# A change to a kernel

A Trainium2 kernel in Tile for eight cores. Each change is traced through the code before it is run; then its result is given, and at the end why.

## The inputs

From the reference program:

~~~python
D_MODEL = 1024
BATCH = 1
SEQ = 1024
DEPTH = 1
CHUNK = 64
BLOCK_Q = 128
SB_HEADS = 8
SB_HEAD_DIM = 64
SB_WIDTH = SB_HEADS * SB_HEAD_DIM
DIFF_HEADS = 4
DIFF_HEAD_DIM = 64
DIFF_WIDTH = DIFF_HEADS * 2 * DIFF_HEAD_DIM
REL_BUCKETS = 32
REL_MAX_DIST = 128
D_FF = 4 * D_MODEL
N_BRANCHES = 2
IN_COLS = 3 * SB_WIDTH + 3 * DIFF_WIDTH + N_BRANCHES * D_MODEL
NORM_EPS = 1e-6
kernel_name = "hybrid_stickbreak_diffattn_block"
_drawn_inputs = setup_float32
def setup_float32(seed: int = 0) -> dict:
    key = jax.random.key(0)
    ks = jax.random.split(key, 20)
    f32 = jnp.float32
    def w(k, shape, fan_in):
        return jax.random.normal(k, shape, f32) * (fan_in ** -0.5)
    def gain(k, shape):
        return 1.0 + 0.02 * jax.random.normal(k, shape, f32)
    return {
        "x": jax.random.normal(ks[0], (BATCH, SEQ, D_MODEL), f32),
        "w_in": w(ks[1], (DEPTH, D_MODEL, IN_COLS), D_MODEL),
        "w_sb_out": w(ks[2], (DEPTH, SB_WIDTH, D_MODEL), SB_WIDTH),
        "w_diff_out": w(ks[3], (DEPTH, DIFF_WIDTH, D_MODEL), DIFF_WIDTH),
        "w_o": w(ks[4], (DEPTH, D_MODEL, D_MODEL), D_MODEL),
        "lambda_q1": 0.1 * jax.random.normal(ks[5], (DEPTH, DIFF_HEAD_DIM), f32),
        "lambda_k1": 0.1 * jax.random.normal(ks[6], (DEPTH, DIFF_HEAD_DIM), f32),
        "lambda_q2": 0.1 * jax.random.normal(ks[7], (DEPTH, DIFF_HEAD_DIM), f32),
        "lambda_k2": 0.1 * jax.random.normal(ks[8], (DEPTH, DIFF_HEAD_DIM), f32),
        "w_subln": gain(ks[9], (DEPTH, 2 * DIFF_HEAD_DIM)),
        "rel_bias": 0.5 * jax.random.normal(ks[10], (REL_BUCKETS, DIFF_HEADS), f32),
        "g_pre_mix": gain(ks[11], (DEPTH, D_MODEL)),
        "g_post_mix": gain(ks[12], (DEPTH, D_MODEL)),
        "g_pre_mlp": gain(ks[13], (DEPTH, D_MODEL)),
        "g_post_mlp": gain(ks[14], (DEPTH, D_MODEL)),
        "w_up": w(ks[15], (DEPTH, D_MODEL, D_FF), D_MODEL),
        "w_down": w(ks[16], (DEPTH, D_FF, D_MODEL), D_FF),
    }
def setup_float32(seed=0):
    import zlib
    import numpy as np
    out = dict(_drawn_inputs(seed))
    spreads = {}
    factors = {'lambda_q1': 64.0,
     'w_subln': 4.401,
     'g_post_mix': 10.551,
     'g_pre_mlp': 12.679,
     'g_post_mlp': 18.233}
    for name, (base, spread) in spreads.items():
        noise = np.random.default_rng([zlib.crc32(name.encode()), seed]).standard_normal(out[name].shape)
        drawn = base * np.exp(spread * noise) if base else spread * noise
        out[name] = __import__('jax').numpy.asarray(drawn.astype(out[name].dtype))
    for name, factor in factors.items():
        out[name] = (out[name] * factor).astype(out[name].dtype)
    return out
def setup_inputs():
    return {k: jnp.asarray(v).astype(jnp.bfloat16) for k, v in setup_float32(0).items()}
~~~

## The kernel

This version passes the check below.

~~~python
import contextlib
import concourse.bass as bass
import concourse.tile as tile
from concourse import mybir
from concourse.libnrt import PhysicalAddress
from concourse.replica_groups import get_dma_mask_from_physical, logical_to_physical_core_id
F32 = mybir.dt.float32
BF = mybir.dt.bfloat16
AF = mybir.ActivationFunctionType
OP = mybir.AluOpType
AX = mybir.AxisListType
POOL = mybir.EngineType.Pool
ALL = [list(range(8))]
EPS = 1e-6
STARTS = [0, 1, 2, 3, 4, 5, 6, 7, 8, 12, 16, 23, 32, 46, 64, 91]
def input_shard_spec():
    return {
        "rel_bias": (None, ("core_a", "core_b")),
        "w_up": (None, None, "hbm"),
        "w_down": (None, "hbm", None),
    }
def route(arm, rank):
    phys = logical_to_physical_core_id(int(arm.logical) - int(arm.logical) % 8 + rank)
    pa = PhysicalAddress.from_phys(phys)
    mask = get_dma_mask_from_physical(arm.pa.phys, phys)
    return dict(pid=pa.pnc, routing_id=pa.rid, dma_engine_mask=mask), bin(mask).count("1")
def kernel(tc, ins, outs):
    nc = tc.nc
    out = outs[0]
    x = ins["x"]
    w_in = ins["w_in"]
    pid = nc.partition_id()
    pe, act, dve, pool = nc.tensor, nc.scalar, nc.vector, nc.gpsimd
    act.preload_act_table_set("natural_log_exp_and_others")
    st = contextlib.ExitStack()
    with st:
        cst = st.enter_context(tc.sbuf_pool(name="cst", bufs=1))
        sm = st.enter_context(tc.sbuf_pool(name="sm", bufs=2))
        early = contextlib.ExitStack()
        wk = early.enter_context(tc.sbuf_pool(name="wk", bufs=2))
        ps = st.enter_context(tc.psum_pool(name="ps", bufs=1))
        dram = st.enter_context(tc.tile_pool(name="dram", bufs=1, space=bass.MemoryType.DRAM))
        def big(name, shape=(128, 1024)):
            return ps.tile(list(shape), F32, name=name, tag="big", bufs=2)
        def bank(shape, dt, name):
            return ps.tile(shape, dt, name=name, tag="bank", bufs=3)
        ident = cst.tile([128, 128], BF, name="ident")
        pool.memset(ident[:], 1.0)
        pool.affine_select(ident[:], ident[:], pattern=[[1, 128]], compare_op=OP.is_equal, fill=0.0, base=0, channel_multiplier=-1)
        nhalf = cst.tile([128, 4], F32, name="nhalf")
        pool.memset(nhalf[:], -0.5)
        xts = {t: wk.tile([128, 1024], BF, name="xt", bufs=8) for t in range(7, -1, -1)}
        def load_x(t):
            nc.sync.dma_start(out=xts[t][:], in_=x[0, 128 * t:128 * t + 128, :])
        wA = cst.tile([128, 8, 128], BF, name="wA")
        wB = cst.tile([128, 8, 128], BF, name="wB")
        wV = cst.tile([128, 8, 192], BF, name="wV")
        def wcols(off, n):
            return w_in[0, :, bass.ds(off, n)].rearrange("(k p) n -> p k n", p=128)
        gcol = cst.tile([17, 128], BF, name="gcol")
        nc.scalar.dma_start(out=gcol[0:8, :], in_=ins["g_pre_mix"][0, :].rearrange("(k p) -> k p", p=128))
        load_x(7)
        nc.scalar.dma_start(out=gcol[8:16, :], in_=ins["g_pre_mlp"][0, :].rearrange("(k p) -> k p", p=128))
        nc.scalar.dma_start(out=gcol[16:17, :], in_=ins["w_subln"][0:1, :])
        load_x(6)
        nc.sync.dma_start(out=wA[:, :, 0:64], in_=wcols(pid * 64, 64))
        nc.sync.dma_start(out=wA[:, :, 64:128], in_=wcols(pid * 64 + 1536, 64))
        nc.sync.dma_start(out=wB[:, :, 0:64], in_=wcols(pid * 64 + 512, 64))
        nc.sync.dma_start(out=wB[:, :, 64:128], in_=wcols(pid * 64 + 2048, 64))
        load_x(5)
        nc.sync.dma_start(out=wV[:, :, 0:64], in_=wcols(pid * 64 + 1024, 64))
        load_x(4)
        nc.sync.dma_start(out=wV[:, :, 64:192], in_=wcols((pid // 2) * 128 + 2560, 128))
        for t in range(3, -1, -1):
            load_x(t)
        tab0 = cst.tile([1, 32], BF, name="tab0")
        nc.sync.dma_start(out=tab0[:], in_=ins["rel_bias"][:, 0:1].rearrange("b o -> o b"))
        lams = []
        for n in ("lambda_q1", "lambda_k1", "lambda_q2", "lambda_k2"):
            lt = cst.tile([128, 64], BF, name="l_" + n)
            nc.sync.dma_start(out=lt[:], in_=ins[n][0:1, :].to_broadcast([128, 64]))
            lams.append(lt)
        wsb = cst.tile([128, 4, 1024], BF, name="wsb")
        wG = cst.tile([128, 8, 2048], BF, name="wG", tag="wG")
        wdf = cst.tile([128, 4, 1024], BF, name="wdf")
        wo = cst.tile([128, 8, 1024], BF, name="wo")
        wup = cst.tile([128, 8, 2048], BF, name="wup")
        xown = cst.tile([128, 1024], BF, name="xown")
        gpostB = cst.tile([128, 1024], BF, name="gpostB")
        gpmB = cst.tile([128, 1024], BF, name="gpmB")
        for k in range(8):
            nc.sync.dma_start(out=wG[:, k, :], in_=w_in[0, 128 * k:128 * k + 128, 3072:5120])
        nc.sync.dma_start(out=wsb[:], in_=ins["w_sb_out"][0].rearrange("(k p) n -> p k n", p=128))
        nc.sync.dma_start(out=wdf[:], in_=ins["w_diff_out"][0].rearrange("(k p) n -> p k n", p=128))
        for k in range(2):
            nc.sync.dma_start(out=wo[:, 4 * k:4 * k + 4, :], in_=ins["w_o"][0, 512 * k:512 * k + 512, :].rearrange("(k p) n -> p k n", p=128))
        nc.sync.dma_start(out=xown[:], in_=x[0, bass.ds(pid * 128, 128), :])
        nc.sync.dma_start(out=gpostB[:], in_=ins["g_post_mix"][0:1, :].to_broadcast([128, 1024]))
        for k in range(8):
            nc.sync.dma_start(out=wup[:, k, :], in_=ins["w_up"][0, 128 * k:128 * k + 128, :])
        nc.sync.dma_start(out=gpmB[:], in_=ins["g_post_mlp"][0:1, :].to_broadcast([128, 1024]))
        gps = bank([128, 32], BF, "gps")
        pe.transpose(gps[:, 0:17], gcol[:], ident[0:17, 0:17])
        gT = cst.tile([128, 17], BF, name="gT")
        dve.tensor_copy(gT[:], gps[:, 0:17])
        subw = cst.tile([128, 1], F32, name="subw")
        dve.tensor_scalar(subw[:], gT[:, 16:17], 0.4, None, OP.mult)
        ntri = cst.tile([128, 128], BF, name="ntri")
        pool.memset(ntri[:], -1.0)
        pool.affine_select(ntri[:], ntri[:], pattern=[[-1, 128]], compare_op=OP.is_ge, fill=0.0, base=0, channel_multiplier=1)
        nones = cst.tile([128, 128], BF, name="nones")
        pool.memset(nones[:], -1.0)
        cap = cst.tile([128, 128], BF, name="cap")
        pool.memset(cap[:], 3.0e38)
        pool.affine_select(cap[:], cap[:], pattern=[[1, 128]], compare_op=OP.is_gt, fill=0.0, base=0, channel_multiplier=-1)
        hT = wk.tile([128, 8, 1024], BF, name="hT", bufs=1)
        qT = cst.tile([128, 1024], BF, name="qT")
        kT = cst.tile([128, 1024], BF, name="kT")
        V = cst.tile([128, 8, 192], BF, name="V")
        lcum = cst.tile([128, 1024], BF, name="lcum")
        dve.memset(lcum[:], 0.0)
        yps = ps.tile([128, 8, 64], F32, name="yps", tag="acc", bufs=1)
        def rms_rstd(ss, n, name):
            r = sm.tile([128, 1], F32, name=name)
            pool.tensor_scalar(r[:], ss, 1.0 / n, EPS, OP.mult, OP.add)
            pool.tensor_tensor(r[:], r[:], nhalf[:, 0:1], OP.pow)
            return r
        def norm_transpose(t):
            xt = xts[t]
            ss = sm.tile([128, 1], F32, name="ss")
            junk = wk.tile([128, 1024], BF, name="junk")
            act.activation(junk[:], xt[:], AF.Square, accum_out=ss[:])
            r = rms_rstd(ss[:], 1024, "rstd")
            xn = wk.tile([128, 1024], BF, name="xn")
            dve.tensor_scalar(xn[:], xt[:], r[:], None, OP.mult)
            pt = bank([128, 8, 128], BF, "pt")
            for k in range(8):
                pe.transpose(pt[:, k, :], xn[:, 128 * k:128 * k + 128], ident[:])
            dve.tensor_tensor(hT[:, :, 128 * t:128 * t + 128], pt[:], gT[:, 0:8].unsqueeze(2).to_broadcast([128, 8, 128]), OP.mult)
        def project(c0):
            pab = bank([128, 512], F32, "pab")
            for k in range(8):
                pe.matmul(pab[:, 0:256], lhsT=wA[:, k, :], rhs=hT[:, k, c0:c0 + 256], start=(k == 0), stop=(k == 7))
            for k in range(8):
                pe.matmul(pab[:, 256:512], lhsT=wB[:, k, :], rhs=hT[:, k, c0:c0 + 256], start=(k == 0), stop=(k == 7))
            act.activation(qT[:, c0:c0 + 256], pab[:, 0:256], AF.Copy, scale=0.125)
            act.activation(kT[:, c0:c0 + 256], pab[:, 256:512], AF.Copy)
            pv = bank([128, 2, 192], F32, "pv")
            for u in range(2):
                for k in range(8):
                    pe.matmul(pv[:, u, :], lhsT=hT[:, k, c0 + 128 * u:c0 + 128 * u + 128], rhs=wV[:, k, :], start=(k == 0), stop=(k == 7))
            t = c0 // 128
            act.activation(V[:, t:t + 2, :], pv[:], AF.Copy)
        last = {}
        def stick(j):
            n = 1024 - 128 * j
            z = big("z")
            chunks = [(a, min(a + 512, n)) for a in range(0, n, 512)]
            for a, b in chunks:
                pe.matmul(z[:, a:b], lhsT=kT[0:64, 128 * j:128 * j + 128], rhs=qT[0:64, 128 * j + a:128 * j + b], start=True, stop=True)
            e = wk.tile([128, 1024], F32, name="e")
            act.activation(e[:, :n], z[:, :n], AF.Exp)
            last["ln"] = act.activation(e[:, :n], e[:, :n], AF.Ln, bias=1.0)
            L = wk.tile([128, 1024], BF, name="L")
            dve.scalar_tensor_tensor(L[:, :n], z[:, :n], 20.0, e[:, :n], OP.max, OP.min)
            dve.tensor_tensor(L[:, 0:128], L[:, 0:128], cap[:], OP.min)
            for a, b in chunks:
                pe.matmul(z[:, a:b], lhsT=ntri[:], rhs=L[:, a:b], start=False, stop=True, skip_group_check=True)
                if j < 7:
                    pe.matmul(z[:, a:b], lhsT=nones[:], rhs=lcum[:, 128 * j + a:128 * j + b], start=False, stop=True, skip_group_check=True)
            if j > 0:
                dve.tensor_tensor(lcum[:, 128 * j:1024], lcum[:, 128 * j:1024], L[:, :n], OP.add)
            w = wk.tile([128, 1024], BF, name="w")
            act.activation(w[:, :n], z[:, :n], AF.Exp)
            dve.tensor_tensor(w[:, 0:128], w[:, 0:128], cap[:], OP.min)
            for t in range(j, 8):
                pe.matmul(yps[:, t, :], lhsT=w[:, 128 * (t - j):128 * (t - j) + 128], rhs=V[:, j, 0:64], start=(j == 7 and t == 7), stop=(j == 0), skip_group_check=True)
        for p in range(3, -1, -1):
            norm_transpose(2 * p + 1)
            norm_transpose(2 * p)
            project(256 * p)
            stick(2 * p + 1)
            stick(2 * p)
        hown = cst.tile([128, 8, 128], BF, name="hown")
        dve.tensor_copy(hown[:], hT[:, :, bass.ds(pid * 128, 128)])
        tab = cst.tile([1, 32], F32, name="tab")
        tabf = cst.tile([1, 32], F32, name="tabf")
        pool.tensor_copy(tabf[:], tab0[:])
        pool.tensor_scalar(tab[:], tabf[:], tabf[0:1, 15:16], None, OP.subtract)
        gvec = cst.tile([1, 384], BF, name="gvec")
        pool.memset(gvec[:], 0.0)
        for b in range(16):
            lo = STARTS[b]
            hi = STARTS[b + 1] - 1 if b < 15 else 255
            if b < 15:
                pool.tensor_copy(gvec[0:1, 255 - hi:255 - lo + 1], tab[0:1, b:b + 1].to_broadcast([1, hi - lo + 1]))
            lo2, hi2 = max(lo, 1), min(hi, 63)
            if hi2 >= lo2:
                pool.tensor_copy(gvec[0:1, 255 + lo2:255 + hi2 + 1], tab[0:1, 16 + b:17 + b].to_broadcast([1, hi2 - lo2 + 1]))
        gd = dram.tile([1, 384], BF, name="gd")
        nc.gpsimd.dma_start(out=gd[:], in_=gvec[:])
        brev = cst.tile([128, 256], BF, name="brev")
        gap = gd[:]
        nc.gpsimd.dma_start(out=brev[:], in_=bass.AP(gap.tensor, gap.offset, [[1, 128], [1, 256]]))
        pool.memset(brev[64:128, 192:256], -1.0e30)
        jrev = cst.tile([128, 128], BF, name="jrev")
        pool.memset(jrev[:], 1.0)
        pool.affine_select(jrev[:], jrev[:], pattern=[[1, 128]], compare_op=OP.is_equal, fill=0.0, base=-127, channel_multiplier=1)
        ysend = cst.tile([128, 8, 64], BF, name="ysend")
        dve.tensor_copy(ysend[:], yps[:])
        yrecv = cst.tile([128, 8, 64], BF, name="yrecv")
        with tc.collective(replica_groups=ALL, shared_outs=[yrecv[:]], sems=1, stream="a") as cc:
            (sem,) = cc.sems
            inc = cc.remote_dma_broadcast_einops(yrecv[:], ysend[:], remote_sem=sem, rearrange="R p S f -> S p R f")
            cc.wait_inc(sem, inc, acquire=[yrecv[:]])
        dsend = cst.tile([128, 8, 128], BF, name="dsend")
        for t in range(7, -1, -1):
            nk = 128 * (t + 1)
            s = big("s")
            for a in range(0, nk, 512):
                b = min(a + 512, nk)
                pe.matmul(s[:, a:b], lhsT=qT[64:128, 128 * t:128 * t + 128], rhs=kT[64:128, a:b], start=True, stop=True)
            for o in range(2):
                kt = t - 1 + o
                if kt >= 0:
                    pe.matmul(s[:, 128 * kt:128 * kt + 128], lhsT=jrev[:], rhs=brev[:, 128 * o:128 * o + 128], start=False, stop=True, skip_group_check=True)
            nm = sm.tile([128, 1], F32, name="nm")
            dve.tensor_reduce(nm[:], s[:, :nk], AX.X, OP.max, negate=True)
            P = wk.tile([128, 1024], BF, name="P")
            l = sm.tile([128, 1], F32, name="l")
            act.activation(P[:, :nk], s[:, :nk], AF.Exp, bias=nm[:], accum_out=l[:])
            rl = sm.tile([128, 1], F32, name="rl")
            dve.reciprocal(rl[:], l[:])
            tp = bank([128, 8, 128], BF, "tp")
            for j in range(t + 1):
                pe.transpose(tp[:, j, :], P[:, 128 * j:128 * j + 128], ident[:])
            PT = wk.tile([128, 8, 128], BF, name="PT")
            dve.tensor_copy(PT[:, 0:t + 1, :], tp[:, 0:t + 1, :])
            o_ = ps.tile([128, 128], F32, name="o_", tag="acc", bufs=1)
            for j in range(t + 1):
                pe.matmul(o_[:], lhsT=PT[:, j, :], rhs=V[:, j, 64:192], start=(j == 0), stop=(j == t))
            dve.tensor_scalar(dsend[:, t, :], o_[:], rl[:], None, OP.mult)
        drecv = cst.tile([128, 8, 128], BF, name="drecv")
        with tc.collective(replica_groups=ALL, shared_outs=[drecv[:]], sems=1, stream="a") as cc:
            (sem,) = cc.sems
            inc = cc.remote_dma_broadcast_einops(drecv[:], dsend[:], remote_sem=sem, rearrange="R p S f -> S p R f")
            cc.wait_inc(sem, inc, acquire=[drecv[:]])
        lsum = cst.tile([128, 2], F32, name="lsum")
        lj = cst.tile([128, 64], F32, name="lj")
        for i in range(2):
            dve.tensor_tensor(lj[:], lams[2 * i][:], lams[2 * i + 1][:], OP.mult)
            dve.tensor_reduce(lsum[:, i:i + 1], lj[:], AX.X, OP.add)
        lexp = cst.tile([128, 2], F32, name="lexp")
        act.activation(lexp[:], lsum[:], AF.Exp)
        neglam = cst.tile([128, 1], F32, name="neglam")
        dve.tensor_tensor(neglam[:], lexp[:, 1:2], lexp[:, 0:1], OP.subtract)
        dve.tensor_scalar(neglam[:], neglam[:], 0.2, None, OP.subtract)
        sg = cst.tile([128, 16, 128], BF, name="sg")
        with tc.issue_after(last["ln"].ins):
            for g in range(4):
                pg = bank([128, 4, 128], F32, "pg")
                for m in range(4):
                    c = 128 * (4 * g + m)
                    for k in range(8):
                        pe.matmul(pg[:, m, :], lhsT=wG[:, k, c:c + 128], rhs=hown[:, k, :], start=(k == 0), stop=(k == 7))
                act.activation(sg[:, 4 * g:4 * g + 4, :], pg[:], AF.Tanh, scale=0.5)
        tpy = bank([128, 4, 128], BF, "tpy")
        yr = yrecv[:].rearrange("p (a b) f -> p a (b f)", b=2)
        for a in range(4):
            pe.transpose(tpy[:, a, :], yr[:, a, :], ident[:])
        yT = cst.tile([128, 4, 128], BF, name="yT")
        dve.tensor_scalar(yT[:], tpy[:], 0.5, None, OP.mult)
        psb = big("psb", (128, 8, 128))
        for nt in range(8):
            for k in range(4):
                pe.matmul(psb[:, nt, :], lhsT=wsb[:, k, 128 * nt:128 * nt + 128], rhs=yT[:, k, :], start=(k == 0), stop=(k == 3))
        t1 = cst.tile([128, 8, 128], BF, name="t1")
        dve.scalar_tensor_tensor(t1[:], sg[:, 0:8, :], 1.0, psb[:], OP.add, OP.mult)
        wdn = cst.tile([128, 16, 1024], BF, name="wdn", tag="wG")
        for k in range(4):
            nc.sync.dma_start(out=wdn[:, 4 * k:4 * k + 4, :], in_=ins["w_down"][0, 512 * k:512 * k + 512, :].rearrange("(k p) n -> p k n", p=128))
        early.close()
        late = st.enter_context(tc.sbuf_pool(name="late", bufs=1, reuse_waits="tile"))
        dr = drecv[:].rearrange("p (h b) f -> p h b f", b=2)
        yd = late.tile([128, 4, 128], F32, name="yd")
        dve.scalar_tensor_tensor(yd[:], dr[:, :, 1, :], neglam[:], dr[:, :, 0, :], OP.mult, OP.add)
        ydq = late.tile([128, 4, 128], F32, name="ydq")
        dve.tensor_tensor(ydq[:], yd[:], yd[:], OP.mult)
        dss = late.tile([128, 4], F32, name="dss")
        dve.tensor_reduce(dss[:], ydq[:], AX.X, OP.add)
        drs = late.tile([128, 4], F32, name="drs")
        pool.tensor_scalar(drs[:], dss[:], 1.0 / 128, EPS, OP.mult, OP.add)
        pool.tensor_tensor(drs[:], drs[:], nhalf[:], OP.pow)
        ydn = late.tile([128, 4, 128], BF, name="ydn")
        dve.tensor_tensor(ydn[:], yd[:], drs[:].unsqueeze(2).to_broadcast([128, 4, 128]), OP.mult)
        tpd = bank([128, 4, 128], BF, "tpd")
        for a in range(4):
            pe.transpose(tpd[:, a, :], ydn[:, a, :], ident[:])
        ydT = late.tile([128, 4, 128], BF, name="ydT")
        dve.tensor_scalar(ydT[:], tpd[:], subw[:], None, OP.mult)
        pdf = big("pdf", (128, 8, 128))
        for nt in range(8):
            for k in range(4):
                pe.matmul(pdf[:, nt, :], lhsT=wdf[:, k, 128 * nt:128 * nt + 128], rhs=ydT[:, k, :], start=(k == 0), stop=(k == 3))
        mT = late.tile([128, 8, 128], BF, name="mT")
        for hh in range(2):
            sl = slice(4 * hh, 4 * hh + 4)
            dve.scalar_tensor_tensor(mT[:, sl, :], sg[:, 8 + 4 * hh:12 + 4 * hh, :], 1.0, pdf[:, sl, :], OP.add, OP.mult)
            dve.tensor_tensor(mT[:, sl, :], mT[:, sl, :], t1[:, sl, :], OP.add)
        po = big("po")
        for c in range(2):
            for k in range(8):
                pe.matmul(po[:, 512 * c:512 * c + 512], lhsT=mT[:, k, :], rhs=wo[:, k, 512 * c:512 * c + 512], start=(k == 0), stop=(k == 7))
        ss1 = late.tile([128, 2], F32, name="ss1")
        junk1 = late.tile([128, 1024], BF, name="junk1")
        for c in range(2):
            act.activation(junk1[:, 512 * c:512 * c + 512], po[:, 512 * c:512 * c + 512], AF.Square, accum_out=ss1[:, c:c + 1])
        ss1t = late.tile([128, 1], F32, name="ss1t")
        dve.tensor_tensor(ss1t[:], ss1[:, 0:1], ss1[:, 1:2], OP.add)
        r1 = rms_rstd(ss1t[:], 1024, "r1")
        x2 = late.tile([128, 1024], BF, name="x2")
        x2f = late.tile([128, 1024], F32, name="x2f")
        x2T = late.tile([128, 8, 128], BF, name="x2T")
        for c in range(2):
            sl = slice(512 * c, 512 * c + 512)
            dve.scalar_tensor_tensor(x2f[:, sl], po[:, sl], r1[:], gpostB[:, sl], OP.mult, OP.mult)
            dve.tensor_tensor(x2[:, sl], x2f[:, sl], xown[:, sl], OP.add)
            tpx = bank([128, 4, 128], BF, "tpx")
            for k in range(4):
                kk = 4 * c + k
                pe.transpose(tpx[:, k, :], x2[:, 128 * kk:128 * kk + 128], ident[:])
            dve.tensor_tensor(x2T[:, 4 * c:4 * c + 4, :], tpx[:], gT[:, 8 + 4 * c:12 + 4 * c].unsqueeze(2).to_broadcast([128, 4, 128]), OP.mult)
        xpT = late.tile([128, 8, 128], BF, name="xpT")
        with tc.collective(replica_groups=ALL, shared_outs=[xpT[:]], sems=1, stream="x") as cc:
            (sem,) = cc.sems
            for arm in tc.SwitchCoreId([POOL], n=128):
                to, n = route(arm, (int(arm.logical) % 8) ^ 1)
                cc.remote_dma(xpT[:], x2T[:], remote_sem=sem, **to)
            cc.wait_inc(sem, 16, acquire=[xpT[:]])
        ss2 = late.tile([128, 1], F32, name="ss2")
        act.activation(junk1[:], x2[:], AF.Square, accum_out=ss2[:])
        r2 = rms_rstd(ss2[:], 1024, "r2")
        r2s = late.tile([128, 1], F32, name="r2s")
        dve.tensor_tensor(r2s[:], r2[:], r2[:], OP.mult)
        r24 = late.tile([128, 1], F32, name="r24")
        dve.tensor_tensor(r24[:], r2s[:], r2s[:], OP.mult)
        uT = late.tile([128, 2, 16, 128], BF, name="uT")
        def up(slot, src):
            for g in range(4):
                pu = bank([128, 4, 128], F32, "pu")
                for m in range(4):
                    c = 128 * (4 * g + m)
                    for k in range(8):
                        pe.matmul(pu[:, m, :], lhsT=wup[:, k, c:c + 128], rhs=src[:, k, :], start=(k == 0), stop=(k == 7))
                rl_ = late.tile([128, 4, 128], BF, name="rl_", bufs=2)
                act.activation(rl_[:], pu[:], AF.Relu)
                dve.tensor_tensor(uT[:, slot, 4 * g:4 * g + 4, :], rl_[:], rl_[:], OP.mult)
        up(0, x2T)
        up(1, xpT)
        def down(slot, name):
            pd = big(name)
            for c in range(2):
                for k in range(16):
                    pe.matmul(pd[:, 512 * c:512 * c + 512], lhsT=uT[:, slot, k, :], rhs=wdn[:, k, 512 * c:512 * c + 512], start=(k == 0), stop=(k == 15))
            return pd
        pdp = down(1, "pdp")
        part = late.tile([128, 1024], BF, name="part")
        for c in range(2):
            sl = slice(512 * c, 512 * c + 512)
            act.activation(part[:, sl], pdp[:, sl], AF.Copy)
        prv = late.tile([128, 1024], BF, name="prv")
        with tc.collective(replica_groups=ALL, shared_outs=[prv[:]], sems=1, stream="p") as cc:
            (sem,) = cc.sems
            for arm in tc.SwitchCoreId([POOL], n=128):
                to, n = route(arm, (int(arm.logical) % 8) ^ 1)
                cc.remote_dma(prv[:], part[:], remote_sem=sem, **to)
            cc.wait_inc(sem, 16, acquire=[prv[:]])
        pdo = down(0, "pdo")
        mf = late.tile([128, 1024], F32, name="mf")
        ss3 = late.tile([128, 2], F32, name="ss3")
        for c in range(2):
            sl = slice(512 * c, 512 * c + 512)
            dve.tensor_tensor(mf[:, sl], pdo[:, sl], prv[:, sl], OP.add)
            act.activation(junk1[:, sl], mf[:, sl], AF.Square, accum_out=ss3[:, c:c + 1])
        ss3t = late.tile([128, 1], F32, name="ss3t")
        dve.tensor_tensor(ss3t[:], ss3[:, 0:1], ss3[:, 1:2], OP.add)
        dve.tensor_tensor(ss3t[:], ss3t[:], r24[:], OP.mult)
        r3 = rms_rstd(ss3t[:], 1024, "r3")
        dve.tensor_tensor(r3[:], r3[:], r2s[:], OP.mult)
        fin = late.tile([128, 1024], BF, name="fin")
        ff = late.tile([128, 1024], F32, name="ff")
        for c in range(2):
            sl = slice(512 * c, 512 * c + 512)
            dve.scalar_tensor_tensor(ff[:, sl], mf[:, sl], r3[:], gpmB[:, sl], OP.mult, OP.mult)
            dve.tensor_tensor(fin[:, sl], ff[:, sl], x2[:, sl], OP.add)
        falls = [late.tile([128, 2, 1024], BF, name="fall%d" % i) for i in range(4)]
        with tc.collective(replica_groups=ALL, shared_outs=[f[:] for f in falls], sems=4, stream="g") as cc:
            sems = cc.sems
            for arm in tc.SwitchCoreId([POOL], n=128):
                r = int(arm.logical) % 8
                if r:
                    to, n = route(arm, 0)
                    cc.remote_dma(falls[r // 2][:, r % 2, :], fin[:], remote_sem=sems[r // 2], **to)
                else:
                    cc.wait_entry_barrier(synchronizes=[f[:] for f in falls])
                    base = int(arm.logical)
                    me = arm.pa.phys
                    for i in range(4):
                        tot = 0
                        for q in (2 * i, 2 * i + 1):
                            if q:
                                src = logical_to_physical_core_id(base + q)
                                tot += bin(get_dma_mask_from_physical(src, me)).count("1")
                        cc.wait_inc(sems[i], tot, acquire=[falls[i][:]])
        with tc.If(pid == 0):
            nc.sync.dma_start(out=out[0, 0:128, :], in_=fin[:])
            nc.scalar.dma_start(out=out[0, 128:256, :], in_=falls[0][:, 1, :])
            for i in range(1, 4):
                eng = nc.sync if i % 2 else nc.scalar
                eng.dma_start(out=out[0, 256 * i:256 * i + 256, :].rearrange("(r p) f -> p r f", p=128), in_=falls[i][:])
~~~

## The check

Each version is built for the chip and then run in the instruction-level simulator with its race detector on. The run must end, and the outputs must be finite and agree with the reference within bounds. A version can fail by a data race, a semaphore race, a deadlock, NaN or inf, wrong values, a read of memory that it has not written, or a refusal by the build. The simulator fills memory that was never written with NaN and refuses most reads of bytes that still belong to an earlier tile. Tile gives a tile its slot at its first write; tiles of one tag take their slots in the order in which the code first writes them, while other ready work may be reordered; a deadlock over slots is found when the kernel is built.

## Change 1, to the kernel above

~~~diff
--- before.py
+++ after.py
@@ -49,56 +49,66 @@
         pool.affine_select(ident[:], ident[:], pattern=[[1, 128]], compare_op=OP.is_equal, fill=0.0, base=0, channel_multiplier=-1)
         nhalf = cst.tile([128, 4], F32, name="nhalf")
         pool.memset(nhalf[:], -0.5)
-        xts = {t: wk.tile([128, 1024], BF, name="xt", bufs=8) for t in range(7, -1, -1)}
-        def load_x(t):
-            nc.sync.dma_start(out=xts[t][:], in_=x[0, 128 * t:128 * t + 128, :])
+        xown = cst.tile([128, 1024], BF, name="xown")
+        nc.sync.dma_start(out=xown[:], in_=x[0, bass.ds(pid * 128, 128), :])
+        gcol = cst.tile([17, 128], BF, name="gcol")
+        nc.scalar.dma_start(out=gcol[0:8, :], in_=ins["g_pre_mix"][0, :].rearrange("(k p) -> k p", p=128))
+        nc.scalar.dma_start(out=gcol[8:16, :], in_=ins["g_pre_mlp"][0, :].rearrange("(k p) -> k p", p=128))
+        nc.scalar.dma_start(out=gcol[16:17, :], in_=ins["w_subln"][0:1, :])
         wA = cst.tile([128, 8, 128], BF, name="wA")
         wB = cst.tile([128, 8, 128], BF, name="wB")
         wV = cst.tile([128, 8, 192], BF, name="wV")
         def wcols(off, n):
             return w_in[0, :, bass.ds(off, n)].rearrange("(k p) n -> p k n", p=128)
-        gcol = cst.tile([17, 128], BF, name="gcol")
-        nc.scalar.dma_start(out=gcol[0:8, :], in_=ins["g_pre_mix"][0, :].rearrange("(k p) -> k p", p=128))
-        load_x(7)
-        nc.scalar.dma_start(out=gcol[8:16, :], in_=ins["g_pre_mlp"][0, :].rearrange("(k p) -> k p", p=128))
-        nc.scalar.dma_start(out=gcol[16:17, :], in_=ins["w_subln"][0:1, :])
-        load_x(6)
         nc.sync.dma_start(out=wA[:, :, 0:64], in_=wcols(pid * 64, 64))
         nc.sync.dma_start(out=wA[:, :, 64:128], in_=wcols(pid * 64 + 1536, 64))
         nc.sync.dma_start(out=wB[:, :, 0:64], in_=wcols(pid * 64 + 512, 64))
         nc.sync.dma_start(out=wB[:, :, 64:128], in_=wcols(pid * 64 + 2048, 64))
-        load_x(5)
+        tab0 = cst.tile([1, 32], BF, name="tab0")
+        nc.scalar.dma_start(out=tab0[:], in_=ins["rel_bias"][:, 0:1].rearrange("b o -> o b"))
         nc.sync.dma_start(out=wV[:, :, 0:64], in_=wcols(pid * 64 + 1024, 64))
-        load_x(4)
         nc.sync.dma_start(out=wV[:, :, 64:192], in_=wcols((pid // 2) * 128 + 2560, 128))
-        for t in range(3, -1, -1):
-            load_x(t)
-        tab0 = cst.tile([1, 32], BF, name="tab0")
-        nc.sync.dma_start(out=tab0[:], in_=ins["rel_bias"][:, 0:1].rearrange("b o -> o b"))
+        wsb = cst.tile([128, 4, 1024], BF, name="wsb")
+        wG = cst.tile([128, 8, 2048], BF, name="wG")
+        wdf = cst.tile([128, 4, 1024], BF, name="wdf")
+        wo = cst.tile([128, 8, 1024], BF, name="wo")
+        wup = cst.tile([128, 8, 2048], BF, name="wup")
+        wdn1 = cst.tile([128, 8, 1024], BF, name="wdn1")
+        gpostB = cst.tile([128, 1024], BF, name="gpostB")
+        gpmB = cst.tile([128, 1024], BF, name="gpmB")
         lams = []
         for n in ("lambda_q1", "lambda_k1", "lambda_q2", "lambda_k2"):
             lt = cst.tile([128, 64], BF, name="l_" + n)
-            nc.sync.dma_start(out=lt[:], in_=ins[n][0:1, :].to_broadcast([128, 64]))
-            lams.append(lt)
-        wsb = cst.tile([128, 4, 1024], BF, name="wsb")
-        wG = cst.tile([128, 8, 2048], BF, name="wG", tag="wG")
-        wdf = cst.tile([128, 4, 1024], BF, name="wdf")
-        wo = cst.tile([128, 8, 1024], BF, name="wo")
-        wup = cst.tile([128, 8, 2048], BF, name="wup")
-        xown = cst.tile([128, 1024], BF, name="xown")
-        gpostB = cst.tile([128, 1024], BF, name="gpostB")
-        gpmB = cst.tile([128, 1024], BF, name="gpmB")
-        for k in range(8):
-            nc.sync.dma_start(out=wG[:, k, :], in_=w_in[0, 128 * k:128 * k + 128, 3072:5120])
-        nc.sync.dma_start(out=wsb[:], in_=ins["w_sb_out"][0].rearrange("(k p) n -> p k n", p=128))
-        nc.sync.dma_start(out=wdf[:], in_=ins["w_diff_out"][0].rearrange("(k p) n -> p k n", p=128))
-        for k in range(2):
-            nc.sync.dma_start(out=wo[:, 4 * k:4 * k + 4, :], in_=ins["w_o"][0, 512 * k:512 * k + 512, :].rearrange("(k p) n -> p k n", p=128))
-        nc.sync.dma_start(out=xown[:], in_=x[0, bass.ds(pid * 128, 128), :])
-        nc.sync.dma_start(out=gpostB[:], in_=ins["g_post_mix"][0:1, :].to_broadcast([128, 1024]))
-        for k in range(8):
-            nc.sync.dma_start(out=wup[:, k, :], in_=ins["w_up"][0, 128 * k:128 * k + 128, :])
-        nc.sync.dma_start(out=gpmB[:], in_=ins["g_post_mlp"][0:1, :].to_broadcast([128, 1024]))
+            lams.append((lt, ins[n][0:1, :].to_broadcast([128, 64])))
+        queue = []
+        paced = []
+        def sync_dep(a, b):
+            tc.add_manual_dep(a.ins, b.ins.name, mybir.DependencyInfo(mybir.DependencyClass.Sync, mybir.DependencyReason.DATA), reason="pace")
+        def pload(dst, src, first=None):
+            d = nc.sync.dma_start(out=dst, in_=src)
+            if first is not None:
+                sync_dep(d, first)
+            if len(paced) >= 3:
+                sync_dep(d, paced[-3])
+            paced.append(d)
+            return d
+        def load_rest(first):
+            for k in range(8):
+                pload(wG[:, k, :], w_in[0, 128 * k:128 * k + 128, 3072:5120], first)
+            for k in range(2):
+                pload(wsb[:, 2 * k:2 * k + 2, :], ins["w_sb_out"][0, 256 * k:256 * k + 256, :].rearrange("(k p) n -> p k n", p=128))
+            for lt, src in lams:
+                pload(lt[:], src)
+            for k in range(2):
+                pload(wdf[:, 2 * k:2 * k + 2, :], ins["w_diff_out"][0, 256 * k:256 * k + 256, :].rearrange("(k p) n -> p k n", p=128))
+            for k in range(4):
+                pload(wo[:, 2 * k:2 * k + 2, :], ins["w_o"][0, 256 * k:256 * k + 256, :].rearrange("(k p) n -> p k n", p=128))
+            pload(gpostB[:], ins["g_post_mix"][0:1, :].to_broadcast([128, 1024]))
+            for k in range(8):
+                pload(wup[:, k, :], ins["w_up"][0, 128 * k:128 * k + 128, :])
+            for k in range(4):
+                pload(wdn1[:, 2 * k:2 * k + 2, :], ins["w_down"][0, 256 * k:256 * k + 256, :].rearrange("(k p) n -> p k n", p=128))
+            pload(gpmB[:], ins["g_post_mlp"][0:1, :].to_broadcast([128, 1024]))
         gps = bank([128, 32], BF, "gps")
         pe.transpose(gps[:, 0:17], gcol[:], ident[0:17, 0:17])
         gT = cst.tile([128, 17], BF, name="gT")
@@ -113,7 +123,7 @@
         cap = cst.tile([128, 128], BF, name="cap")
         pool.memset(cap[:], 3.0e38)
         pool.affine_select(cap[:], cap[:], pattern=[[1, 128]], compare_op=OP.is_gt, fill=0.0, base=0, channel_multiplier=-1)
-        hT = wk.tile([128, 8, 1024], BF, name="hT", bufs=1)
+        hT = cst.tile([128, 8, 8, 128], BF, name="hT", tag="hT")
         qT = cst.tile([128, 1024], BF, name="qT")
         kT = cst.tile([128, 1024], BF, name="kT")
         V = cst.tile([128, 8, 192], BF, name="V")
@@ -125,33 +135,36 @@
             pool.tensor_scalar(r[:], ss, 1.0 / n, EPS, OP.mult, OP.add)
             pool.tensor_tensor(r[:], r[:], nhalf[:, 0:1], OP.pow)
             return r
-        def norm_transpose(t):
-            xt = xts[t]
-            ss = sm.tile([128, 1], F32, name="ss")
-            junk = wk.tile([128, 1024], BF, name="junk")
-            act.activation(junk[:], xt[:], AF.Square, accum_out=ss[:])
-            r = rms_rstd(ss[:], 1024, "rstd")
-            xn = wk.tile([128, 1024], BF, name="xn")
-            dve.tensor_scalar(xn[:], xt[:], r[:], None, OP.mult)
-            pt = bank([128, 8, 128], BF, "pt")
-            for k in range(8):
-                pe.transpose(pt[:, k, :], xn[:, 128 * k:128 * k + 128], ident[:])
-            dve.tensor_tensor(hT[:, :, 128 * t:128 * t + 128], pt[:], gT[:, 0:8].unsqueeze(2).to_broadcast([128, 8, 128]), OP.mult)
+        ss = sm.tile([128, 1], F32, name="ss")
+        junk = wk.tile([128, 1024], BF, name="junk")
+        act.activation(junk[:], xown[:], AF.Square, accum_out=ss[:])
+        r = rms_rstd(ss[:], 1024, "rstd")
+        xn = wk.tile([128, 1024], BF, name="xn", bufs=1)
+        dve.tensor_scalar(xn[:], xown[:], r[:], None, OP.mult)
+        pt = bank([128, 8, 128], BF, "pt")
+        for k in range(8):
+            pe.transpose(pt[:, k, :], xn[:, 128 * k:128 * k + 128], ident[:])
+        hown = cst.tile([128, 8, 128], BF, name="hown")
+        dve.tensor_tensor(hown[:], pt[:], gT[:, 0:8].unsqueeze(2).to_broadcast([128, 8, 128]), OP.mult)
+        with tc.collective(replica_groups=ALL, shared_outs=[hT[:]], sems=1, stream="h") as cc:
+            (sem,) = cc.sems
+            inc = cc.remote_dma_broadcast_einops(hT[:].rearrange("p r k c -> p r (k c)"), hown[:].rearrange("p k c -> p (k c)"), remote_sem=sem, repeat="R p f -> S p R f")
+            cc.wait_inc(sem, inc, acquire=[hT[:]])
+        last = {}
         def project(c0):
             pab = bank([128, 512], F32, "pab")
             for k in range(8):
-                pe.matmul(pab[:, 0:256], lhsT=wA[:, k, :], rhs=hT[:, k, c0:c0 + 256], start=(k == 0), stop=(k == 7))
+                pe.matmul(pab[:, 0:256], lhsT=wA[:, k, :], rhs=hT[:, c0 // 128:c0 // 128 + 2, k, :], start=(k == 0), stop=(k == 7))
             for k in range(8):
-                pe.matmul(pab[:, 256:512], lhsT=wB[:, k, :], rhs=hT[:, k, c0:c0 + 256], start=(k == 0), stop=(k == 7))
-            act.activation(qT[:, c0:c0 + 256], pab[:, 0:256], AF.Copy, scale=0.125)
+                pe.matmul(pab[:, 256:512], lhsT=wB[:, k, :], rhs=hT[:, c0 // 128:c0 // 128 + 2, k, :], start=(k == 0), stop=(k == 7))
+            last['q'] = act.activation(qT[:, c0:c0 + 256], pab[:, 0:256], AF.Copy, scale=0.125)
             act.activation(kT[:, c0:c0 + 256], pab[:, 256:512], AF.Copy)
             pv = bank([128, 2, 192], F32, "pv")
             for u in range(2):
                 for k in range(8):
-                    pe.matmul(pv[:, u, :], lhsT=hT[:, k, c0 + 128 * u:c0 + 128 * u + 128], rhs=wV[:, k, :], start=(k == 0), stop=(k == 7))
+                    pe.matmul(pv[:, u, :], lhsT=hT[:, c0 // 128 + u, k, :], rhs=wV[:, k, :], start=(k == 0), stop=(k == 7))
             t = c0 // 128
             act.activation(V[:, t:t + 2, :], pv[:], AF.Copy)
-        last = {}
         def stick(j):
             n = 1024 - 128 * j
             z = big("z")
@@ -175,17 +188,12 @@
             dve.tensor_tensor(w[:, 0:128], w[:, 0:128], cap[:], OP.min)
             for t in range(j, 8):
                 pe.matmul(yps[:, t, :], lhsT=w[:, 128 * (t - j):128 * (t - j) + 128], rhs=V[:, j, 0:64], start=(j == 7 and t == 7), stop=(j == 0), skip_group_check=True)
-        for p in range(3, -1, -1):
-            norm_transpose(2 * p + 1)
-            norm_transpose(2 * p)
-            project(256 * p)
-            stick(2 * p + 1)
-            stick(2 * p)
-        hown = cst.tile([128, 8, 128], BF, name="hown")
-        dve.tensor_copy(hown[:], hT[:, :, bass.ds(pid * 128, 128)])
+        project(768)
+        load_rest(last["q"])
         tab = cst.tile([1, 32], F32, name="tab")
         tabf = cst.tile([1, 32], F32, name="tabf")
-        pool.tensor_copy(tabf[:], tab0[:])
+        tcopy = pool.tensor_copy(tabf[:], tab0[:])
+        sync_dep(tcopy, last['q'])
         pool.tensor_scalar(tab[:], tabf[:], tabf[0:1, 15:16], None, OP.subtract)
         gvec = cst.tile([1, 384], BF, name="gvec")
         pool.memset(gvec[:], 0.0)
@@ -198,14 +206,20 @@
             if hi2 >= lo2:
                 pool.tensor_copy(gvec[0:1, 255 + lo2:255 + hi2 + 1], tab[0:1, 16 + b:17 + b].to_broadcast([1, hi2 - lo2 + 1]))
         gd = dram.tile([1, 384], BF, name="gd")
-        nc.gpsimd.dma_start(out=gd[:], in_=gvec[:])
+        nc.sync.dma_start(out=gd[:], in_=gvec[:])
         brev = cst.tile([128, 256], BF, name="brev")
         gap = gd[:]
-        nc.gpsimd.dma_start(out=brev[:], in_=bass.AP(gap.tensor, gap.offset, [[1, 128], [1, 256]]))
-        pool.memset(brev[64:128, 192:256], -1.0e30)
+        nc.sync.dma_start(out=brev[:], in_=bass.AP(gap.tensor, gap.offset, [[1, 128], [1, 256]]))
+        dve.memset(brev[64:128, 192:256], -1.0e30)
         jrev = cst.tile([128, 128], BF, name="jrev")
         pool.memset(jrev[:], 1.0)
         pool.affine_select(jrev[:], jrev[:], pattern=[[1, 128]], compare_op=OP.is_equal, fill=0.0, base=-127, channel_multiplier=1)
+        stick(7)
+        stick(6)
+        for p in range(2, -1, -1):
+            project(256 * p)
+            stick(2 * p + 1)
+            stick(2 * p)
         ysend = cst.tile([128, 8, 64], BF, name="ysend")
         dve.tensor_copy(ysend[:], yps[:])
         yrecv = cst.tile([128, 8, 64], BF, name="yrecv")
@@ -248,7 +262,7 @@
         lsum = cst.tile([128, 2], F32, name="lsum")
         lj = cst.tile([128, 64], F32, name="lj")
         for i in range(2):
-            dve.tensor_tensor(lj[:], lams[2 * i][:], lams[2 * i + 1][:], OP.mult)
+            dve.tensor_tensor(lj[:], lams[2 * i][0][:], lams[2 * i + 1][0][:], OP.mult)
             dve.tensor_reduce(lsum[:, i:i + 1], lj[:], AX.X, OP.add)
         lexp = cst.tile([128, 2], F32, name="lexp")
         act.activation(lexp[:], lsum[:], AF.Exp)
@@ -276,9 +290,9 @@
                 pe.matmul(psb[:, nt, :], lhsT=wsb[:, k, 128 * nt:128 * nt + 128], rhs=yT[:, k, :], start=(k == 0), stop=(k == 3))
         t1 = cst.tile([128, 8, 128], BF, name="t1")
         dve.scalar_tensor_tensor(t1[:], sg[:, 0:8, :], 1.0, psb[:], OP.add, OP.mult)
-        wdn = cst.tile([128, 16, 1024], BF, name="wdn", tag="wG")
+        wdn2 = cst.tile([128, 8, 1024], BF, name="wdn2", tag="hT")
         for k in range(4):
-            nc.sync.dma_start(out=wdn[:, 4 * k:4 * k + 4, :], in_=ins["w_down"][0, 512 * k:512 * k + 512, :].rearrange("(k p) n -> p k n", p=128))
+            pload(wdn2[:, 2 * k:2 * k + 2, :], ins["w_down"][0, 1024 + 256 * k:1280 + 256 * k, :].rearrange("(k p) n -> p k n", p=128))
         early.close()
         late = st.enter_context(tc.sbuf_pool(name="late", bufs=1, reuse_waits="tile"))
         dr = drecv[:].rearrange("p (h b) f -> p h b f", b=2)
@@ -361,7 +375,7 @@
             pd = big(name)
             for c in range(2):
                 for k in range(16):
-                    pe.matmul(pd[:, 512 * c:512 * c + 512], lhsT=uT[:, slot, k, :], rhs=wdn[:, k, 512 * c:512 * c + 512], start=(k == 0), stop=(k == 15))
+                    pe.matmul(pd[:, 512 * c:512 * c + 512], lhsT=uT[:, slot, k, :], rhs=(wdn1 if k < 8 else wdn2)[:, k % 8, 512 * c:512 * c + 512], start=(k == 0), stop=(k == 15))
             return pd
         pdp = down(1, "pdp")
         part = late.tile([128, 1024], BF, name="part")
~~~

### Trace

1. Hunks in the diff's order.
   - Loads: the eight `xts` tiles go and `xown` is loaded first. `tab0` moves to the scalar queue. `wG` loses `tag="wG"`. `wdn1` `[128, 8, 1024]` is new in `cst`. The weight loads become `pload` calls inside `load_rest`, with manual Sync edges.
   - `hT` moves from `wk` to `cst`, becomes `[128, 8, 8, 128]`, and takes tag `"hT"`.
   - Norm: `norm_transpose` goes. One norm of `xown` fills `hown`, and a collective on stream `"h"` with one semaphore fills `hT`.
   - `project` indexes `hT[:, c0 // 128 ..., k, :]`, and `last` moves up.
   - Order: `project(768)`, `load_rest`, bias table, `stick(7)`, `stick(6)`, then three pairs. The `gd` and `brev` DMAs go to sync, and the `brev` memset goes to VectorE.
   - `lams[...]` gains `[0]`. `wdn2` `[128, 8, 1024]` takes tag `"hT"`. `down` picks `wdn1` or `wdn2`.

2. First hunk, names and first reads. `xown` is written by its sync DMA before `act.activation(junk[:], xown[:], AF.Square, ...)`. `gcol` gets rows 0-7, 8-15 and 16 from three DMAs before its transpose. `tab0` is read by `tcopy`. Each `lt` is only declared at the loop; `pload(lt[:], src)` in `load_rest` writes it, long before the `lams[2 * i][0]` reads. All names have a writer.

3. Does the pacing chain form a cycle? Trip 0: `wG[:, 0, :]` depends on `first`, the q copy of `project(768)`, with `paced` empty. Trip 3: it depends on `first` and on `paced[0]`. The last entry of `load_rest` is `gpmB`, which depends on the load three before it. Every `paced` edge runs from a later DMA to an earlier one, and `project(768)` needs only `hT`, `wA` and `wB`, which are loaded outside the chain. No edge points forward, so there is no cycle.

4. The `gd` and `brev` DMAs now go to the sync queue and stand in the code after about 35 paced loads. Their source `gvec` needs Pool work after `tcopy`, whose extra edge is also the q copy. Does any paced load wait for `brev`? None of those in `load_rest` depends on its data; they write fresh tiles. The DRAM write of `gd` followed by its read is a tracked dependency through a Tile tile. Delay only.

5. The new collective. `hown` is `[p, k, c]`, flattened to 1024 elements. `hT` viewed as `p r (k c)` has eight blocks of 1024, one per sender `R`, and core r owns tokens 128r to 128r+127. `project(768)` reads `hT[:, 6:8, k, :]`, a moving operand of 2 × 128 = 256 columns matching `pab[:, 0:256]`. `project(0)` reads blocks 0 and 1. The V matmul for u=1 at c0=768 reads block 7. Partition comes from dim 0, so the operand is legal. `cc.wait_inc(sem, inc, acquire=[hT[:]])` precedes the reads. The builder's treatment of `repeat=` is not in the printed lines.

6. PSUM: `gps`, `pt`, `pab` and `pv` stay on tag `bank` with 3 bufs, `z` stays on `big` with 2 bufs, and `yps` stays on `acc`. `pt` is one 2 KiB bank. `stick(7)` still comes first, with `start=(j == 7 and t == 7)`, so the order of the group's flags is unchanged.

7. `wdn2` reuses the `hT` slot. The readers of `hT` are the four `project` calls; the old `dve.tensor_copy(hown[:], hT...)` is gone. After them the slot is free, and the remote writes into `hT` were all counted by the wait before the first `project`. `down` with k=7 reads `wdn1[:, 7]`, and with k=8 reads `wdn2[:, 0]`, whose load starts at row 1024 = 128 × 8. The indices agree.

8. Space, early phase, in bytes per partition. In `cst`, the weights are `wG` 32768, `wup` 32768, `wo` 16384, `wdn1` 16384, `hT`/`wdn2` 16384, `wsb` 8192 and `wdf` 8192, together 131072. The mid-size tiles are `wA`+`wB`+`wV` 7168, `xown`+`gpostB`+`gpmB` 6144, `qT`+`kT`+`V`+`lcum` 9216, `hown` 2048, the four send/receive tiles 6144, `sg` 4096, `yT` 1024 and `t1` 2048, together 37888. Small tiles are about 3900. The total is about 172860. `wk` holds `junk` 4096, `xn` 2048, `e` 8192 and `L`, `w`, `P`, `PT` at 4096 each, which is 30720. The sum is about 203600. The Trainium skill's SBUF page gives about 208 KiB usable, 212992. The early phase fits; the earlier kernel stood at about 205700 there.

9. Space, late phase. `early.close()` gives back only the 30720 of `wk`; `cst` stays open in `st`. `late` with `bufs=1` holds:
   - `yd` 2048, `ydq` 2048, `ydn` 1024, `ydT` 1024: 6144
   - `mT` 2048, `junk1` 2048, `x2` 2048, `x2f` 4096, `x2T` 2048, `xpT` 2048: 20480 running
   - `uT` 8192, `rl_` 2 × 1024: 30720 running
   - `part` 2048, `prv` 2048, `mf` 4096, `fin` 2048, `ff` 4096: 45056 running
   - `falls` 4 × 4096: 61440

   With `cst` the sum is about 234300. That exceeds 212992 by some 21000, and exceeds even the full 224 KiB, 229376.

10. Does the same sum pass for the kernel before the change? There `hT` lay in `wk` and was released by `early.close()`, and all 32768 of `wdn` shared the slot of `wG`. `cst` was about 140090, so with `late` about 201500, under the limit. The change adds 16384 for `hT` and 16384 for `wdn1` to a pool that never closes. The counting method is therefore consistent with the kernel that builds.

11. Could names share slots in `late`? Each tile there has its own name. The four `falls` are live together in one collective, so they need separate slots. Even without `falls`, 172860 + 45056 = 217916 is over 212992. Nothing in the printed lines lets `cst` tiles such as `wG` hand their bytes to `late`.

12. Weighing: data flow, semaphores, indices and slot order show no fault. The late-phase space does not fit, and that is settled at build time, before any schedule runs. The forecast is a refusal by the build for lack of SBUF. The remaining doubt is whether the allocator reuses dead `cst` slots across pools, which the printed lines do not show.

Verdict before the run: the build refuses it (chance of passing: 13 in 100).

### Result

The version was refused by the build.

~~~text
ValueError: Not enough space for pool "late" with 60.28125 kb per partition, max_allocated=0 in MemoryType.SB. There was 38.3125 kb per partition left
Pool allocated at kernel.py:344
~~~

## Trying a fix

Step 9 found this. The message's 60.28125 kb for "late" is its 61440 bytes plus small tiles; 38.3125 kb remain beside the still open `cst`, 21.96875 kb short. `wG`, 32 kb and last read by the gate matmuls before `early.close()`, belongs in `wk`.

~~~diff
--- before.py
+++ after.py
@@ -70,5 +70,5 @@
         nc.sync.dma_start(out=wV[:, :, 64:192], in_=wcols((pid // 2) * 128 + 2560, 128))
         wsb = cst.tile([128, 4, 1024], BF, name="wsb")
-        wG = cst.tile([128, 8, 2048], BF, name="wG")
+        wG = wk.tile([128, 8, 2048], BF, name="wG", bufs=1)
         wdf = cst.tile([128, 4, 1024], BF, name="wdf")
         wo = cst.tile([128, 8, 1024], BF, name="wo")
~~~

With `wG` in `wk`, `early.close()` frees its 32 kb, so 70.3125 kb remain for the 60.28125 kb of "late". `bufs=1` leaves the early total of about 203600 bytes unchanged, under 212992. Late tiles laid over `wG` must wait for the gate matmuls, which need nothing from `late`, so no cycle appears. The remaining risk is a fault that the refusal hid, in the stream "h" broadcast, the `repeat=` pattern or the manual edges. Chance of passing: 83 in 100.

The patched version passed the check.

The run confirms that the patched version builds and passes, so neither the broadcast nor the manual edges hid a fault the check finds; it was not run on a chip. The patch cures the fault and keeps every part of the change. It gives up only freedom of order: `late` tiles laid over `wG` must wait for the gate matmuls. The free space of 70.3125 kb is arithmetic, printed by no run.

## Why change 1 failed

A pool takes up its space until it is closed, whether its tiles are still read or not, and a new pool must fit beside all the open ones; the code's `ExitStack` calls and the message bear this out. In the passing kernel two things protected `late`: `hT` lay in `wk` and was released, and the whole `wdn` took the slot of `wG`.

On a chip. The build refuses this version, so no program exists and nothing reaches a chip.

The trace in hindsight. Step 9 decided it. Two numbers are low. Step 8 says "Small tiles are about 3900", but the printed `cst` shapes padded to 32 bytes give 4128, and `sm` adds 512 more. The early total of about 203600, which the fix repeats, is therefore 204320, still under 212992. Step 9's 61440 for `late` leaves out nine small tiles, 288 bytes. The fault is unaffected: the overrun of "some 21000" is 22496 by the message. Step 11's claim that `late` would not fit even without `falls` holds: it would need 45344 bytes against 39232.

Step 3 says that `project(768)` needs only `hT`, `wA` and `wB`; it also reads `wV`, whose loads lie outside the paced chain too, so the finding of no cycle stands. Step 5 left `repeat=` open as unprinted; the patched version keeps that line and passed. The doubt in step 12, whether dead `cst` slots are reused across pools, is settled by the refusal: they were not.

To carry over. When a change moves a tile from a pool that closes early into one that stays open, or stops two tiles sharing a tag, add up the open pools again at the point where the next pool is opened, not only at the early peak.
